# A change to a kernel

A Trainium2 kernel in raw Bass. Each change is traced through the code before it is run; then its result is given, and at the end why.

## The inputs

From the reference program:

~~~python
D_MODEL = 1024
BATCH = 1
SEQ = 512
DEPTH = 1
HEAD_DIM = D_MODEL // 16
RET_HEADS = 8
NSA_HEADS = 8
NSA_KV_GROUPS = 2
HEADS_PER_GROUP = NSA_HEADS // NSA_KV_GROUPS
RET_WIDTH = RET_HEADS * HEAD_DIM
NSA_WIDTH = NSA_HEADS * HEAD_DIM
MIX_WIDTH = RET_WIDTH + NSA_WIDTH
KV_WIDTH = NSA_KV_GROUPS * HEAD_DIM
RET_CHUNK = 128
RET_ROPE_BASE = 10000.0
NSA_ROPE_BASE = 500000.0
ROPE_DIM = HEAD_DIM // 4
CMP_BLOCK = 32
CMP_STRIDE = 16
CMP_HIDDEN = 256
SLC_BLOCK = 64
SLC_TOPK = 16
WINDOW = 512
NSA_QBLK = 64
NEG = -1e30
BIG = 1e9
EPS = 1e-6
SPLITS = (RET_WIDTH, RET_WIDTH, RET_WIDTH, RET_WIDTH, NSA_WIDTH, 6 * KV_WIDTH, 3 * NSA_HEADS, NSA_WIDTH)
PROJ_WIDTH = sum(SPLITS)
CHUNK = 64
HEAD_DIM_2 = 64
H_SB = 8
H_CH = 8
W_SB = H_SB * HEAD_DIM_2
W_CH = H_CH * HEAD_DIM_2
MIX_WIDTH_2 = W_SB + W_CH
LOOKBACK = 8
BAND = (LOOKBACK + 1) * CHUNK
REL_CLIP = 128
Q_BLOCK = 128
D_FF = 2816
PLE_DIM = 256
NEG_INF = -1e30
_drawn_inputs = setup_inputs
def setup_inputs(seed=0):
    out = dict(first_inputs(seed))
    for name, value in second_inputs(seed + 1).items():
        if name != "x":
            out[name + "_2"] = value
    return out
def setup_inputs(seed=0):
    import zlib
    import numpy as np
    out = dict(_drawn_inputs(seed))
    spreads = {}
    factors = {'g_post': 2.729,
     'cmp_pe_k': 8.0,
     'cmp_w1_k': 2.773,
     'cmp_w2_k': 2.838,
     'cmp_pe_v': 4.865,
     'rel_bias_2': 8.0,
     'g_ffn2_pre_2': 2.855,
     'g_ffn2_post_2': 4.161}
    for name, (base, spread) in spreads.items():
        noise = np.random.default_rng([zlib.crc32(name.encode()), seed]).standard_normal(out[name].shape)
        drawn = base * np.exp(spread * noise) if base else spread * noise
        out[name] = __import__('jax').numpy.asarray(drawn.astype(out[name].dtype))
    for name, factor in factors.items():
        out[name] = (out[name] * factor).astype(out[name].dtype)
    return out
~~~

## The kernel

This version passes the check below. Parts that the changes do not touch are left out, as marked.

~~~python
from contextlib import ExitStack
import numpy as np
import concourse.bass as bass
from concourse import mybir
P = 128
SEQ = 512
DM = 1024
KT = DM // P
TT = SEQ // P
HD = 64
NH = 8
FF = 2816
# ... lines 13 to 31 left out
D_P1, D_P2, D_F1, D_D1, D_P5, D_P6, D_F2, D_D2, D_PP, D_PG = 0, 32, 40, 84, 108, 132, 140, 184, 208, 210
# ... lines 33 to 42 left out
def build(nc, a):
    with ExitStack() as ctx:
        base = nc.sbuf_base
        base = (base + 63) // 64 * 64
        KB = 1024
        OFF_X = base
        OFF_U = OFF_X + 16 * KB
# ... lines 50 to 59 left out
        UL = at("UL", OFF_U + 16 * KB, [P, KT, SEQ], F32R)
# ... lines 61 to 78 left out
        MRH, MRL = hb("MRH", 0, [P, 4, SEQ], F32R), hb("MRL", 8, [P, 4, SEQ], F32R)
# ... lines 80 to 88 left out
        KPH, KPL = hb("KPH", 48, [P, 4, P], F32R), hb("KPL", 50, [P, 4, P], F32R)
        SCT = at("SCT", OFF_U + 4 * KB, [P, 2, SEQ])
        HIDT = hb("HIDT", 62, [P, 2, 2, 62])
        SCB = at("SCB", OFF_U, [P, TT, NH, 32])
        QAH, QAL = hb("QAH", 0, [P, 4, SEQ], F32R), hb("QAL", 8, [P, 4, SEQ], F32R)
        KAH, KAL = hb("KAH", 16, [P, 4, SEQ], F32R), hb("KAL", 24, [P, 4, SEQ], F32R)
        VAH, VAL = hb("VAH", 32, [P, 4, SEQ], F32R), hb("VAL", 40, [P, 4, SEQ], F32R)
        QBH, QBL = hb("QBH", 48, [P, 4, SEQ], F32R), hb("QBL", 56, [P, 4, SEQ], F32R)
        KBH, KBL = hb("KBH", 64, [P, 4, SEQ], F32R), hb("KBL", 72, [P, 4, SEQ], F32R)
        VBH, VBL = hb("VBH", 80, [P, 4, SEQ], F32R), hb("VBL", 88, [P, 4, SEQ], F32R)
        YA, YB = hb("YA", 0, [P, 4, SEQ]), hb("YB", 8, [P, 4, SEQ])
        SQA = hb("SQA", 16, [P, 4, SEQ])
        MBH, MBL = hb("MBH", 16, [P, 4, SEQ], F32R), hb("MBL", 24, [P, 4, SEQ], F32R)
        MAH = at("MAH", OFF_U, [P, 4, SEQ], F32R)
        MAL = at("MAL", OFF_U + 8 * KB, [P, 4, SEQ], F32R)
# ... lines 104 to 110 stand in the diff
        for n in range(2):
            KEPT[f"w{n}"] = tuple(at(f"KEPT_W{n}{part}", OFF_WH + (2 * n + part) * 4 * KB, [P, 1024], F32R) for part in range(2))
        TAIL_AT = ((0, 44), (3, 47), (6, 50), (9, 53), (12, 56), (16, 19), (22, 25), (28, 60))
        TAIL_H = [hb(f"TAIL_H{m}", kb, [P, TAIL], F32R) for m, (kb, _) in enumerate(TAIL_AT)]
        TAIL_L = [hb(f"TAIL_L{m}", kb, [P, TAIL], F32R) for m, (_, kb) in enumerate(TAIL_AT)]
        EP = hb("EP", 0, [P, KT, SEQ])
        YE = hb("YE", 32, [P, KT, SEQ])
        T = [at(f"T{n}", OFF_T + n * 2 * KB, [P, SEQ]) for n in range(12)]
        FC = [at(f"FC{n}", OFF_T + (4 + 2 * n) * 2 * KB, [P, 16, 2, NC]) for n in range(2)]
        AH = at("AH", OFF_WH, [P, 4, SEQ], F32R)
        AL = at("AL", OFF_WH + 8 * KB, [P, 4, SEQ], F32R)
        W_S = [at(f"W_S{n}", OFF_WH + (12 + 2 * n) * KB, [P, SEQ]) for n in range(2)]
        POSI = at("POSI", OFF_T + 11 * 2 * KB, [P, SEQ], I32)
        SQ = at("SQ", OFF_U + 16 * KB, [P, 2, SEQ])
        CROW = at("CROW", OFF_T + 4 * 2 * KB, [P, DM])
# ... lines 126 to 159 left out
        B = [nc.alloc_psum_tensor(f"B{n}", [P, SEQ], F32) for n in range(8)]
# ... lines 161 to 168 left out
        w_hi, w_lo, mm = sem("w_hi"), sem("w_lo"), sem("mm")
        class Chain:
            def __init__(self, eng, name):
                self.eng, self.sem, self.n = eng, sem(name), 0
            def done(self, ins):
# ... lines 174 to 183 left out
        def wait(eng, s, value):
            if value > 0:
                eng.wait_ge(*((s.sem, s.base + value) if isinstance(s, Event) else (s, value)))
        uses, last = {}, {}
        def use(phase, index, bank, event, value):
            uses[phase, index] = (bank, last.get(bank))
            last[bank] = (event, value)
        def plan_banks():
            n, gates = 0, 0
            for d in range(32):
                if P1_KIND[d] == ROT:
                    use("p1", d, n % 3, E["q_copy"], P1_ROT[d] + 1)
                elif P1_KIND[d] == GATE:
                    gates += 1
                    use("p1", d, n % 3, E["gates"], gates)
                elif P1_KIND[d] == CMP:
                    use("p1", d, n % 3, E["k_flat"], 8 * (d - 20 + 1))
                n += P1_KIND[d] != TOK
            for first, up, down, t, n0 in (("p2", "f1", "d1", 0, 0), ("p6", "f2", "d2", 4, FT)):
                if first == "p6":
# ... lines 204 to 210 stand in the diff
                for m in range(8):
                    use(down, m, DOWN_BANK[m], E["y_copy"], 8 * (t + 3) + SECOND_HALF.index(m) + 1)
            for m in range(8):
                use("pp", m, m % 4, E["ep"], m + 1)
            for n in range(16):
                use("pg", n, n % 4, E["pl_s"], n + 1)
        def mm3(out, lh, ll, rh, rl, start, stop, **kw):
            nc.tensor.matmul(out, lh, rh, start=start, stop=False, **kw)
            nc.tensor.matmul(out, lh, rl, start=False, stop=False, **kw)
            return nc.tensor.matmul(out, ll, rh, start=False, stop=stop, **kw)
        E = {n: Event(n) for n in (
            "silu_c converted ada_dot shift gain_cols x_sq angle sines x_stats x_ln x_rstd u_t u_hi u_lo "
            "y_copy y_sq y_sum y_st y_ln y_rstd y_t x_new nu_hi nu_lo n_sq n_sum n_st n_ln n_rstd half "
            "q_copy q_swap q_rot q_hi q_lo v_hi v_lo k_flat gates "
            "ret_s ret_p ret_hi ret_lo ret_pv gn_x gn_c gn_sq gn_g gn_v gn_ln gn_std gn_m gn_hi gn_lo "
# ... lines 226 to 230 left out
        pl_y, at_x, at_m, at_hi, at_lo = (Event(n) for n in "pl_y at_x at_m at_hi at_lo".split())
        f_g, f_s, f_u, f_h, f_hh, f_hl = (sem(n) for n in "f_g f_s f_u f_h f_hh f_hl".split())
        NSA = {n: Event("nsa_" + n) for n in "s max exp rec sc tr hi lo pv".split()}
        BAND = {n: Event("", NSA[n], 64) for n in "s max exp rec sc tr hi lo pv".split()}
        SBN = {n: Event("sbn_" + n) for n in "y sq sum st ln std m hi lo".split()}
        BDN = {n: Event("", SBN[n], {"y": 8, "st": 2, "sum": 2, "ln": 1, "std": 1}.get(n, 4)) for n in "y sq sum st ln std m hi lo".split()}
# ... lines 237 to 239 left out
        R_BANK = [B[3], B[4], B[5], B[6]]
# ... lines 241 to 256 left out
        def kept_weights(phase, m):
            return (TAIL_H[m], TAIL_L[m]) if phase in ("d1", "d2") else KEPT[KEPT_AT[phase][m]]
        PHASE_OF = {}
        for phase, d0 in (("p2", D_P2), ("d1", D_D1 + 16), ("p6", D_P6), ("d2", D_D2 + 16), ("pg", D_PG)):
            for m in range(8):
                PHASE_OF[d0 + m] = (phase, m)
# ... lines 263 to 274 left out
        def band_unit(h, i):
            L = (i + 1) * P
# ... lines 277 to 286 left out
        def _(sp):
            def load(d, slot):
                for d0 in (D_D1, D_D2):
                    if d0 <= d < d0 + 24:
                        part, m = divmod(d - d0, 8)
                        w = TAIL if part == 2 else 1024
                        sp.dma_start(RAW[:, slot, 0:w], a["stream"][d0 + 3 * m + part, :, 0:w]).then_inc(raw_here[slot], 16)
# ... lines 294 to 326 left out
        def _(pool):
# ... lines 328 to 343 left out
            pool.wait_ge(mm, D_P2)
            for kv in range(2):
                fetch(W1[:, kv, :, :], a["w1"][kv], w1_here)
# ... lines 347 to 349 left out
            scale_weights(NSA_UNITS, NSA)
# ... lines 351 to 386 left out
            pool.wait_ge(mm, D_P6)
            fetch(BIAS[:, :, :], a["bias"], bias_here)
            def drop_later(tile, done):
                done.mark(nc.gpsimd.affine_select(out=tile[:, 0:P], in_=tile[:, 0:P], pattern=[[1, P]],
# ... lines 391 to 404 left out
            scale_weights(BAND_UNITS, BAND)
            sum_heads(BDN)
# ... lines 407 to 418 left out
        def _(act):
# ... lines 420 to 426 left out
            def hi_of_weights(d):
                act.wait_ge(raw_here[d % SLOTS], 16 * (d // SLOTS + 1))
                if d in PHASE_OF:
                    phase, m = PHASE_OF[d]
                    hi = kept_weights(phase, m)[0]
                    if phase in ("d1", "d2"):
                        act.wait_ge(mm, d - m - (8 if m < 5 else 0))
                    f(hi[:, :], RAW[:, d % SLOTS, 0:hi.shape[1]], ACT.Copy).then_inc(w_hi, 1)
                else:
                    f(WH[:, d % SLOTS, :], RAW[:, d % SLOTS, :], ACT.Copy).then_inc(w_hi, 1)
# ... lines 437 to 440 left out
            def y_out(t, n, bank, Y, m=None):
                m = n if m is None else m
                y_square(t, n, bank[:, cols_of(t)])
                E["y_copy"].mark(f(Y[:, m, cols_of(t)], bank[:, cols_of(t)], ACT.Copy))
# ... lines 445 to 486 left out
            hi_of_weights(0)
# ... lines 488 to 491 left out
            hi_of_weights(1)
            hi_of_weights(2)
# ... lines 494 to 497 left out
            hi_of_weights(3)
            for d in range(32):
                if 4 <= d + 2 < 32:
                    hi_of_weights(d + 2)
# ... lines 502 to 508 left out
                bank = B[uses["p1", d][0]] if kind != TOK else None
# ... lines 510 to 526 left out
            for m in range(25):
                if 1 <= m < 17:
                    L = SEQ - P * ((m - 1) % 4)
# ... lines 530 to 568 left out
            def softmax_pairs(units, tag, ahead):
                N = len(units) // 2
                for m in range(N + 6):
# ... lines 572 to 579 left out
                    if m < N:
                        for s in range(2):
                            u = 2 * m + s
                            L, S = units[u]["L"], S_RING[u % 8]
                            wait(act, tag["max"], u + 1)
                            if units[u]["bias"] is None:
                                wait(act, tag["tr"], u - 7)
                                src, scale = S_BANK[u % 4], 1.0
                            else:
                                src, scale = S, -1.0
                            tag["exp"].mark(f(S[:, 0:L], src[:, 0:L], ACT.Exp, scale=scale,
                                              bias=NMAX[:, u % 8:u % 8 + 1], accum_out=SUMS[:, u % 8:u % 8 + 1]))
            def nsa_ahead(m):
                if m >= 12 and (m - 12) % 8 == 0:
                    j = (m - 12) // 8
                    for s in range(2):
                        wait(act, NSA["pv"], 16 * j + 15 + s)
                        wait(act, at_lo, (j // 2) * (1 + s))
                        at_x.mark(f(T[10 + s][pair_rows(j), :], B[s][0:HD, :], ACT.Copy))
                if m in (21, 37):
# ... lines 600 to 614 stand in the diff
                for m in range(8):
                    act.wait_ge(mm, d0 + m + 1)
                    if m == 0:
                        hi_of_weights(up)
                        hi_of_weights(up + 1)
                    elif m < 3:
                        hi_of_weights(up + m + 1)
                    y_out(t + 1, m, B[uses[phase, 8 + m][0]], Y_H)
                    for k in ((), (), (0,), (1, 2), (3, 4), (5, 6), (7,), ())[m]:
                        next_hi(t, k, scale)
                y_rms(t + 1)
            def mlp_up(d0, n0, t, scale):
                for k in range(KT):
                    next_hi(t, k, scale)
                    if k == 3:
# ... lines 630 to 632 left out
                for j in range(4):
                    if j >= 2:
                        hi_of_weights(d0 + j + 2)
# ... lines 636 to 641 left out
                c4 = d0 // 4
# ... lines 643 to 653 left out
            def mlp_down(d0, t, scale):
                table_set(EXP_LN_SET)
                for c in range(16):
                    hi_of_weights(d0 + c + 2)
# ... lines 658 to 660 left out
                for m in range(8):
                    if m + 2 < 8:
                        hi_of_weights(d0 + 16 + m + 2)
                    wait(act, E["half"], 4 * t + m + 1)
                    y_out(t, m, B[DOWN_BANK[m]], Y_U)
                hi_of_weights(d0 + 24)
                for n, m in enumerate(SECOND_HALF):
                    act.wait_ge(mm, d0 + 16 + n + 1)
# ... lines 669 to 671 left out
                    if n == 1:
                        hi_of_weights(d0 + 25)
                    for k in ((), (), (0,), (1, 2), (3,), (4, 5), (6,), (7,))[n]:
                        next_hi(t, k, scale)
                    if scale is None and n in (2, 4):
                        hi_of_weights(D_PG + n // 2 - 1)
            project_out("p2", D_P2, 0, VECS[:, V_F1PRE:V_F1PRE + 8], D_F1)
# ... lines 679 to 681 left out
            hi_of_weights(D_P5 + 2)
            for k in range(KT):
                next_hi(3, k, VECS[:, V_MPRE:V_MPRE + 8])
                if k == 1:
                    hi_of_weights(D_P5 + 3)
# ... lines 687 to 690 left out
            for c in range(24):
                d = D_P5 + c
                if 2 <= c < 22:
                    hi_of_weights(d + 2)
# ... lines 695 to 705 left out
            def head_out(tag, h, Y, done, count):
                p = h // 2
                wait(act, done, count)
# ... lines 709 to 712 left out
            def heads_rstd(tag, bank, tile):
                wait(act, tag["st"], 2)
                tag["ln"].mark(f(tile[:, :], bank[:, :], ACT.Ln, scale=1.0 / SEQ, bias=EPS))
                wait(act, tag["ln"], 1)
                tag["std"].mark(f(tile[:, :], tile[:, :], ACT.Exp, scale=-0.5))
            def heads_hi(tag, p, tiles, MH):
                wait(act, tag["m"], p + 1)
                tag["hi"].mark(f(MH[:, p, :], tiles[p % 2][:, :], ACT.Copy))
            table_set(EXP_LN_SET)
            for n in range(32 + 6):
                if 4 <= n < 36:
                    u = n - 4
                    L = P * (u % 4 + 1)
# ... lines 726 to 728 left out
                if 5 <= n < 37:
                    u = n - 5
                    L = P * (u % 4 + 1)
# ... lines 732 to 734 left out
                if n < 32:
                    L = P * (n % 4 + 1)
                    z = Z_RING[n % 4][:, 0:L]
                    wait(act, E["sb_m"], n + 1)
                    chain.done(f(z, z, ACT.Exp))
# ... lines 740 to 746 left out
                    E["sb_sph"].mark(f(SPH[:, o:o + L], SP_RING[u % 4][:, 0:L], ACT.Copy))
                if n >= 12 and n % 4 == 0:
                    h = (n - 12) // 4
                    if h < 7:
                        head_out(SBN, h, YA, E["sb_pv"], 4 * h + 4)
            head_out(SBN, 7, YA, E["sb_pv"], 32)
            def band_ahead(m):
                if m == 1:
                    heads_rstd(SBN, B[7], T[11])
                if m in (4, 6, 8, 10):
                    heads_hi(SBN, (m - 4) // 2, T[2:4], MAH)
                if m >= 8 and m % 4 == 0:
                    p = (m - 8) // 4
                    for s in range(2):
# ... lines 761 to 769 stand in the diff
            mlp_up(D_F2, 22, 5, VEC2[:, V2_F2PRE:V2_F2PRE + 8])
            mlp_down(D_D2, 6, None)
            for m in range(KT + 2):
                if m < KT:
                    if m % 4 == 3:
                        act.wait_ge(mm, D_PP + m // 4 + 1)
                    else:
                        wait(act, E["pp"], m - m // 4 + 1)
                    E["ep"].mark(f(EP[:, m, :], B[uses["pp", m][0]][:, :], ACT.Copy))
                if m == 1:
                    y_rms(7)
                if m >= 2:
                    next_hi(7, m - 2, None)
                if m in (4, 6, 8):
                    hi_of_weights(D_PG + m // 2)
            for n in range(17):
# ... lines 786 to 789 left out
                if n < 16:
                    m, t = n % 8, 8 + n // 8
                    if n < 3:
                        hi_of_weights(D_PG + 5 + n)
                    if n < 8:
                        wait(act, E["half"], 32 + n + 1)
# ... lines 796 to 798 left out
                    E["pl_s"].mark(f(T[m % 2][:, cols_of(t)], B[uses["pg", n][0]][:, cols_of(t)], ACT.Sigmoid))
# ... lines 800 to 805 left out
        def _(dve):
# ... lines 807 to 809 left out
            def lo_of_weights(d):
                dve.wait_ge(w_hi, d + 1)
                if d in PHASE_OF:
                    hi, lo = kept_weights(*PHASE_OF[d])
                    tt(lo[:, :], RAW[:, d % SLOTS, 0:hi.shape[1]], hi[:, :], ALU.subtract).then_inc(w_lo, 1)
                else:
                    tt(WL[:, d % SLOTS, :], RAW[:, d % SLOTS, :], WH[:, d % SLOTS, :], ALU.subtract).then_inc(w_lo, 1)
            def next_u(t, n, Y, gain, scale, last_stage=False):
# ... lines 818 to 825 left out
                if n >= 2 and not last_stage:
                    k = n - 2
                    wait(dve, E["nu_hi"], 8 * t + k + 1)
                    if scale is None:
                        E["nu_lo"].mark(tt(UL[:, k, h], X[:, k, h], UH[:, k, h], ALU.subtract))
                    else:
                        E["nu_lo"].mark(stt(UL[:, k, h], X[:, k, h], scale[:, k:k + 1], UH[:, k, h], ALU.mult, ALU.subtract))
            dve.wait_ge(pos_here, 16 * 2)
            chain.done(v.tensor_copy(T[10][:, :], POSI[:, :]))
            def reduced(r, q):
                chain.done(ts(q, r, 1.0 / TWO_PI, ROUND, ALU.mult, ALU.add))
                chain.done(ts(q, q, ROUND, None, ALU.subtract))
                for part in TWO_PI_PARTS:
                    chain.done(stt(r, q, -part, r, ALU.mult, ALU.add))
                E["angle"].mark(ts(r, r, PI, -PI, ALU.min, ALU.max))
            chain.done(ts(T[8][:, :], T[10][:, :], COLS[:, 0:1], None, ALU.mult))
            chain.done(ts(T[3][:, :], T[10][:, :], COLS[:, 1:2], None, ALU.mult))
# ... lines 843 to 848 left out
            def modulation(first, end):
                for m in range(first, end):
# ... lines 851 to 855 left out
                ins = tt(MOD[:, first:end], DOTS[:, first:end], VECS[:, V_BADA + first:V_BADA + end], ALU.add)
                E["shift"].mark(ins) if end <= KT else chain.done(ins)
            def u_low(k):
                wait(dve, E["u_hi"], k + 1)
                E["u_lo"].mark(stt(UL[:, k, :], X[:, k, :], MOD[:, k:k + 1], UH[:, k, :], ALU.add, ALU.subtract))
# ... lines 861 to 864 left out
            lo_of_weights(0)
# ... lines 866 to 869 left out
            for n in range(4):
# ... lines 871 to 873 left out
                if n == 0:
                    lo_of_weights(1)
                    lo_of_weights(2)
                u_low(2 * n)
                u_low(2 * n + 1)
            lo_of_weights(3)
            def finish_tables(n):
                wait(dve, E["sines"], 2 * n + 2)
                ts(T[2 * n + 1][:, :], T[2 * n + 1][:, :], COLS[:, 2:3], None, ALU.mult)
                chain.done(tt(T[2 * n][:, :], T[2 * n][:, :], T[2 * n][:, :], ALU.mult))
                chain.done(ts(T[2 * n][:, :], T[2 * n][:, :], -2.0, 1.0, ALU.mult, ALU.add))
            finish_tables(0)
            for d in range(32):
                if 4 <= d + 2 < 32:
                    lo_of_weights(d + 2)
# ... lines 889 to 897 left out
                if kind == CMP:
                    dve.wait_ge(mm, d + 1)
                    kv = d - 20
                    bank = B[uses["p1", d][0]]
# ... lines 902 to 918 left out
                if d in ROT_DONE:
# ... lines 920 to 924 left out
                    chain.done(tt(T[11][:, :], B[3][:, :], S[:, :], ALU.mult))
# ... lines 926 to 928 left out
            def compressed_keys_values():
                wait(dve, E["cmp_kv"], 1)
                for g in range(2):
                    rows = slice(64 * g, 64 * g + 64)
                    tt(KCF[rows, 1, 0:NC], B[6][rows, g * NC:(g + 1) * NC], T[2][rows, NC:SEQ:16], ALU.mult)
                    chain.done(tt(KCF[rows, 2, 0:NC], B[6][rows, 64 + g * NC:64 + (g + 1) * NC], T[3][rows, NC:SEQ:16], ALU.mult))
                    chain.done(tt(KCF[rows, 0, 0:NC], KCF[rows, 1, 0:NC], KCF[rows, 2, 0:NC], ALU.add))
# ... lines 936 to 947 left out
            for m in range(26):
# ... lines 949 to 952 left out
                if m < 16:
                    L = SEQ - P * (m % 4)
# ... lines 955 to 959 left out
                if 1 <= m < 17:
                    L = SEQ - P * ((m - 1) % 4)
# ... lines 962 to 969 left out
                if m == 17:
# ... lines 971 to 973 left out
                    chain.done(v.memset(HV4[:, :, :, :, :], 0.0))
                    for KP in (KPH, KPL):
                        chain.done(v.tensor_copy(KP[:, :, :], BD[:, :, :, :].rearrange("p g j e -> p (g j e)").rearrange("p (j c) -> p j c", j=4)))
# ... lines 977 to 981 left out
                if 13 <= m <= 25 and (m - 13) % 4 == 0:
                    p = (m - 13) // 4
                    wait(dve, E["gn_hi"], p + 1)
                    E["gn_lo"].mark(tt(MRL[:, p, :], GM[:, p, :], MRH[:, p, :], ALU.subtract))
# ... lines 986 to 991 left out
            chain.done(ins)
            mx, sm = STAT[:, 0:4, :], STAT[:, 4:8, :]
            chain.done(v.tensor_reduce(mx, SCB[:, :, :, :], AX.X, ALU.max))
            E["cmp_sub"].mark(tt(SCB[:, :, :, :], SCB[:, :, :, :], mx.unsqueeze(3).broadcast_to([P, TT, NH, 32]), ALU.subtract))
            wait(dve, E["cmp_exp"], 1)
            chain.done(v.tensor_reduce(sm, SCB[:, :, :, :], AX.X, ALU.add))
            chain.done(tt(SCB[:, :, :, :], SCB[:, :, :, :], over_heads(1, NH), ALU.mult))
            chain.done(v.reciprocal(sm, sm))
            chain.done(tt(sm, sm, GLS[:, :, 0:24:3], ALU.mult))
            E["cmp_p"].mark(tt(SCB[:, :, :, :], SCB[:, :, :, :], sm.unsqueeze(3).broadcast_to([P, TT, NH, 32]), ALU.mult))
            def softmax_pairs(units, tag, ahead):
                N = len(units) // 2
                for m in range(N + 6):
# ... lines 1005 to 1017 left out
                    if 3 <= m < N + 3:
                        for s in range(2):
# ... lines 1020 to 1022 left out
                            tag["lo"].mark(tt(AL2[:, u % 4, 0:(i + 1) * P], PT_BANK[s][:, 0:(i + 1) * P],
                                              AH2[:, u % 4, 0:(i + 1) * P], ALU.subtract))
                    if 1 <= m < N + 1:
                        for s in range(2):
                            u = 2 * (m - 1) + s
                            wait(dve, tag["exp"], u + 1)
                            tag["rec"].mark(v.reciprocal(RECS[:, u % 8:u % 8 + 1], SUMS[:, u % 8:u % 8 + 1]))
            def nsa_ahead(m):
                if m in (20, 36):
                    for s in range(2):
                        p = m // 36 + 2 * s
                        wait(dve, at_x, 4 * (m // 36) + 3 + s)
                        at_m.mark(tt(T[10 + s][:, :], T[10 + s][:, :], RG[:, 1, p, :], ALU.mult))
                if m in (21, 37):
                    for s in range(2):
# ... lines 1038 to 1049 stand in the diff
                wait(dve, E["y_rstd"], t + 1)
                for n in range(KT + 2):
                    next_u(t, n, Y_H, gain, scale)
                    if n < 8 and n % 2 == 0:
                        lo_of_weights(up + n // 2)
                wait(dve, E["y_rstd"], t + 2)
                for n in range(KT + 2):
                    next_u(t + 1, n, Y_H, gain, scale)
                wait(dve, E["n_rstd"], t + 2)
            def mlp_up(d0, n0):
                for j in range(4):
                    if j >= 2:
                        lo_of_weights(d0 + j + 2)
                    at_n = n0 + j // 2 + 1
                    dve.wait_ge(mm, d0 + j + 1)
# ... lines 1065 to 1074 left out
                with dve.Fori(1, 11) as i:
                    for j in range(4):
                        nxt = (j + 2) % 4
                        dve.wait_ge(w_hi, i * 4 + (d0 + j + 3))
                        tt(WL[:, nxt, :], RAW[:, nxt, :], WH[:, nxt, :], ALU.subtract).then_inc(w_lo, 1)
                        at_n = n0 + j // 2 + 1
                        dve.wait_ge(mm, i * 4 + (d0 + j + 1))
# ... lines 1082 to 1091 left out
            def mlp_down(d0, t, gain, scale):
                for c in range(22):
                    lo_of_weights(d0 + c + 2)
# ... lines 1095 to 1097 left out
                lo_of_weights(d0 + 24)
                wait(dve, E["y_rstd"], t + 1)
                for n in range(KT + 2):
                    next_u(t, n, Y_U, gain, scale)
                    if n == 2:
                        lo_of_weights(d0 + 25)
                    if scale is None and n in (4, 6):
                        lo_of_weights(D_PG + n // 2 - 2)
            wait(dve, E["gate_cols"], 1)
            project_out(D_P2, 0, GC, VECS[:, V_F1PRE:V_F1PRE + 8], D_F1)
            mlp_up(D_F1, 0)
            chain.done(ts(SC[:, :], VECS[:, V_F1POST:V_F1POST + 8], 0.5, None, ALU.mult))
            mlp_down(D_D1, 2, SC, VECS[:, V_MPRE:V_MPRE + 8])
            wait(dve, E["y_rstd"], 4)
            lo_of_weights(D_P5 + 2)
            for n in range(KT + 2):
                next_u(3, n, Y_U, SC, VECS[:, V_MPRE:V_MPRE + 8])
                if n == 3:
                    lo_of_weights(D_P5 + 3)
            wait(dve, E["n_rstd"], 4)
            n = 0
            for c in range(24):
                d = D_P5 + c
                if 2 <= c < 22:
                    lo_of_weights(d + 2)
# ... lines 1123 to 1133 left out
                else:
                    dve.wait_ge(mm, d + 1)
                    wait(dve, E["p5_lo"], n - 1)
                    q = stt(T[n % 2][:, :], B[uses["p5", n][0]][:, :], P5_SCALE[n], T[6][:, :], ALU.mult, ALU.mult)
# ... lines 1138 to 1141 left out
            for n in range(32 + 8):
                if n < 32:
                    L = P * (n % 4 + 1)
# ... lines 1145 to 1147 left out
                if 1 <= n < 33:
                    u = n - 1
                    L = P * (u % 4 + 1)
# ... lines 1151 to 1159 left out
                if 6 <= n < 38:
                    u = n - 6
                    L = P * (u % 4 + 1)
                    wait(dve, E["sb_hi"], u + 1)
                    E["sb_lo"].mark(tt(AL[:, u % 4, 0:L], P_RING[u % 4][:, 0:L], AH[:, u % 4, 0:L], ALU.subtract))
            def heads_scaled(tag, p, Y, gain, tile, tiles):
                wait(dve, tag["lo"], p - 1)
                tag["m"].mark(stt(tiles[p % 2][:, :], Y[:, p, :], VEC2[:, gain + p:gain + p + 1], tile[:, :], ALU.mult, ALU.mult))
            def heads_lo(tag, p, tiles, MH, ML):
                wait(dve, tag["hi"], p + 1)
                tag["lo"].mark(tt(ML[:, p, :], tiles[p % 2][:, :], MH[:, p, :], ALU.subtract))
            def band_ahead(m):
                if m in (3, 5, 7, 9):
                    wait(dve, SBN["std"], 1)
                    heads_scaled(SBN, (m - 3) // 2, YA, V2_SB, T[11], T[2:4])
                if m in (4, 6, 8, 10):
# ... lines 1176 to 1184 stand in the diff
                    heads_scaled(BDN, p, YB, V2_BAND, T[10], T[4:6])
                if p >= 1:
                    heads_lo(BDN, p - 1, T[4:6], MBH, MBL)
            project_out(D_P6, 4, VECS[:, V_MPOST:V_MPOST + 8], VEC2[:, V2_F2PRE:V2_F2PRE + 8], D_F2)
            mlp_up(D_F2, 22)
            chain.done(ts(SC[:, :], VEC2[:, V2_F2POST:V2_F2POST + 8], 0.5, None, ALU.mult))
            mlp_down(D_D2, 6, SC, None)
            wait(dve, E["y_rstd"], 8)
            for n in range(KT + 2):
                next_u(7, n, Y_U, SC, None)
                if n in (3, 5, 7):
                    lo_of_weights(D_PG + n // 2 + 1)
            PLE_GAIN = VEC2[:, V2_PLE:V2_PLE + 8]
            for n in range(16):
                m, h = n % 8, cols_of(n // 8)
                if n < 3:
                    lo_of_weights(D_PG + 5 + n)
# ... lines 1202 to 1213 left out
        def _(pe):
# ... lines 1215 to 1218 left out
            def y_stats(t):
                h = cols_of(t)
                wait(pe, E["y_sum"], 6 * t + 6)
                if t in (3, 7):
                    wait(pe, E["y_copy"], 8 * t + 8)
# ... lines 1224 to 1237 left out
            def bank_of(phase, n):
                bank, freed = uses[phase, n]
                if freed is not None:
                    wait(pe, *freed)
                return B[bank]
            def feature_chunk(d, out, uh, ul):
                pe.wait_ge(w_lo, d + 1)
                for k in range(KT):
                    ins = mm3(out[:, :], wtile(WH, d, k), wtile(WL, d, k), uh(k), ul(k), k == 0, k == KT - 1)
                ins.then_inc(mm, 1)
            def first_chunks(n):
                pe.wait_ge(w_lo, 1)
                keep_clock(20, WH[:, 0, 0:SEQ], B[7])
                for k in range(KT):
                    wait(pe, E["u_lo"], k + 1)
                    for d in range(n):
                        if k == 0:
                            pe.wait_ge(w_lo, d + 1)
                        ins = mm3(bank_of("p1", d)[:, :], wtile(WH, d, k), wtile(WL, d, k), UH[:, k, :], UL[:, k, :],
# ... lines 1257 to 1267 stand in the diff
                        between()
                    ks = slice(k * P, (k + 1) * P)
                    ins = mm3(out[:, h], hi[:, ks], lo[:, ks], uh(k)[:, h], ul(k)[:, h], k == 0, k == KT - 1)
                if done is mm:
                    ins.then_inc(mm, 1)
                elif done is not None:
                    done.mark(ins)
            def u_ready(t):
                return lambda k: wait(pe, E["nu_lo"], 8 * t + k + 1)
            def token_chunk(d, q, N):
                pe.wait_ge(w_lo, d + 1)
                for kk in range(2):
                    k = 2 * q + kk
                    for t in range(TT):
                        cols = slice(t * P, (t + 1) * P)
                        ins = mm3(B[4 + t][:, 0:N], UH[:, k, cols], UL[:, k, cols], wtile(WH, d, kk, N), wtile(WL, d, kk, N),
                                  k == 0, k == KT - 1)
                ins.then_inc(mm, 1)
            u_in = (lambda k: UH[:, k, :]), (lambda k: UL[:, k, :])
# ... lines 1287 to 1289 left out
            for d in range(32):
# ... lines 1291 to 1298 left out
                else:
                    out = bank_of("p1", d)
# ... lines 1301 to 1334 left out
            for m in range(22):
                if m < 16:
# ... lines 1337 to 1339 left out
                    done = score_pair([R_BANK[(2 * m + s) % 4][:, 0:L] for s in range(2)],
                                      [(KRH[pair_rows(s), p, cols], KRL[pair_rows(s), p, cols]) for s in range(2)],
                                      [(QRH[pair_rows(s), p, kj * P:], QRL[pair_rows(s), p, kj * P:]) for s in range(2)], True)
                    for ins in done:
                        E["ret_s"].mark(ins)
                if 2 <= m < 18:
                    p, kj = divmod(m - 2, 4)
                    L = SEQ - P * kj
# ... lines 1348 to 1389 left out
            def softmax_pairs(units, tag, ahead, first):
                N = len(units) // 2
                for m in range(N + 4):
                    ahead(m)
                    if m < N:
                        pair = units[2 * m:2 * m + 2]
                        L = pair[0]["L"]
                        outs = [S_BANK[(2 * m + s) % 4] for s in range(2)]
                        wait(pe, tag["max" if pair[0]["bias"] is not None else "exp"], 2 * m - 2)
# ... lines 1399 to 1401 left out
                    if 3 <= m < N + 3:
                        for s in range(2):
                            u = 2 * (m - 3) + s
                            wait(pe, tag["sc"], u + 1)
                            wait(pe, tag["lo"], u - 1)
# ... lines 1407 to 1410 left out
                    if m >= 4:
                        for s in range(2):
# ... lines 1413 to 1415 left out
                            started = first(m - 4, s)
                            wait(pe, tag["lo"], u + 1)
# ... lines 1418 to 1422 left out
                if m == 2:
                    wait(pe, E["cmp_p"], 1)
                    wait(pe, E["cmp_bd"], 8)
                    for g in range(2):
                        for i in range(TT):
                            ins = nc.tensor.transpose(PT_BANK[g][:, i * P:(i + 1) * P], SCB[:, i, 4 * g:4 * g + 4, :], IDENT)
                    E["cmp_t"].mark(ins)
                if m == 3:
                    wait(pe, E["cmp_tc"], 2)
                    wait(pe, E["gn_x"], 8)
            def nsa_first(m, s):
                if m % 8 == 0:
                    wait(pe, at_x, 2 * (m // 8 - 1) + s + 1)
                    mat(B[s][0:HD, :], BD[:, s, m // 8, :], PTC[:, s, :], start=True, stop=False, skip_group_check=True)
                return True
# ... lines 1438 to 1446 stand in the diff
            def mlp_up(phase, d0, n0, t):
                for j in range(4):
                    between = None
                    if j == 0:
                        between = lambda: y_stats(t + 1)
                    half_chunk(d0 + j, bank_of(phase, j), *u_in, t, None, between=between,
                               ready=u_ready(t) if j == 0 else None)
                n_stats(t)
                for j in range(4):
                    half_chunk(d0 + j, B[j], *u_in, t + 1, mm, ready=u_ready(t + 1) if j == 0 else None)
                    if j == 1:
                        n_stats(t + 1)
                with pe.Fori(1, 11) as i:
                    for j in range(4):
                        pe.wait_ge(w_lo, i * 4 + (d0 + j + 1))
                        pe.wait_ge((f_g, f_u)[j % 2], i * 2 + (n0 + j // 2 - 1))
                        for k in range(KT):
                            ins = mm3(B[j][:, :], wtile(WH, j, k), wtile(WL, j, k), UH[:, k, :], UL[:, k, :], k == 0, k == KT - 1)
                        ins.then_inc(mm, 1)
            def mlp_down(phase, d0, t, hidden):
                wait(pe, E["y_rstd"], t)
                wait(pe, E["n_rstd"], t)
                for part in range(2):
                    for m in range(8):
                        d = d0 + 8 * part + m
                        pe.wait_ge(w_lo, d + 1)
                        out = bank_of(phase, m) if part == 0 else B[DOWN_BANK[m]]
# ... lines 1474 to 1476 left out
                            ins = mm3(out[:, :], wtile(WH, d, k), wtile(WL, d, k), HH[:, 8 * part + k, :], HL[:, 8 * part + k, :],
                                      part == 0 and k == 0, False, skip_group_check=True)
                        ins.then_inc(mm, 1)
                pe.wait_ge(f_hl, hidden + FT)
                for n in range(16):
                    m, h = SECOND_HALF[n - 8] if n >= 8 else n, cols_of(n // 8)
                    hi, lo = kept_weights(phase, m)
                    pe.wait_ge(w_lo, d0 + 16 + m + 1)
                    if n >= 8:
                        wait(pe, E["y_copy"], 8 * t + m + 1)
                    for k in range(FT - 16):
                        ks = slice(k * P, (k + 1) * P)
                        if n == 9 and k == 5:
                            wait(pe, E["y_copy"], 8 * t + 9)
                            y_stats(t)
# ... lines 1492 to 1501 stand in the diff
                half_chunk(D_P5 + j, bank_of("p5", j), *u_in, 2, None, ready=u_ready(2) if j == 0 else None,
                           between=(lambda: y_stats(3)) if j == 0 else None)
            n_stats(2)
            for j in range(4):
                half_chunk(D_P5 + j, B[j], *u_in, 3, mm, ready=u_ready(3) if j == 0 else None)
                if j == 1:
                    n_stats(3)
            n = 4
            for c in range(4, 24):
                d = D_P5 + c
                if P5_KIND[c] == TOK:
                    if c == 8:
                        wait(pe, E["rt"], 1)
                    if c == 20:
                        wait(pe, E["p5_vlo"], 4)
                    token_chunk(d, c % 4, 512)
                else:
                    out = bank_of("p5", n)
# ... lines 1520 to 1526 left out
            def heads_stats(tag, bank):
                wait(pe, tag["sum"], 2)
                tag["st"].mark(mat(bank[:, :], ONES, SQA[:, 2, :], start=True, stop=False))
                wait(pe, tag["sq"], 4)
                tag["st"].mark(mat(bank[:, :], ONES, SQA[:, 3, :], start=False, stop=True))
            for n in range(32 + 7):
# ... lines 1533 to 1535 left out
                if n < 32:
                    h, kj = n // 4, 3 - n % 4
                    rows, cols = pair_rows(h), slice(kj * P, (kj + 1) * P)
                    L = SEQ - P * kj
# ... lines 1540 to 1544 left out
                if 3 <= n < 35:
                    u = n - 3
                    h, kj = u // 4, 3 - u % 4
                    L = SEQ - P * kj
# ... lines 1549 to 1559 left out
                    o = slice(h * HD, (h + 1) * HD)
                    wait(pe, E["sb_lo"], u + 1)
                    wait(pe, SBN["y"], h - 1)
                    E["sb_pv"].mark(mm3(B[h % 2][0:HD, kj * P:], VAH[:, kj, o], VAL[:, kj, o],
                                        AH[:, u % 4, 0:SEQ - P * kj], AL[:, u % 4, 0:SEQ - P * kj], kj == 3, kj == 0,
                                        skip_group_check=True))
            wait(pe, E["sb_p"], 32)
            def band_ahead(m):
                if m == 1:
                    heads_stats(SBN, B[7])
                if m == 3:
                    wait(pe, SBN["ln"], 1)
            def band_first(m, s):
                if m % 4 == 0:
                    wait(pe, BDN["y"], 2 * (m // 4 - 1) + s + 1) if m else wait(pe, SBN["y"], 7 + s)
# ... lines 1575 to 1586 stand in the diff
            for c in range(2):
                d = D_PP + c
                pe.wait_ge(w_lo, d + 1)
                for m in range(4 * c, 4 * c + 4):
                    out = bank_of("pp", m)
                    for k in range(2):
                        n = 2 * (m % 4) + k
                        ins = mm3(out[:, :], wtile(WH, d, n), wtile(WL, d, n), PTH[:, k, :], PTL[:, k, :], k == 0, k == 1)
                    ins.then_inc(mm, 1) if m % 4 == 3 else E["pp"].mark(ins)
                    if m == 1:
                        y_stats(7)
            for n in range(16):
                m = n % 8
                half_chunk(D_PG + m, bank_of("pg", n), *u_in, 6 + n // 8, E["half"] if n < 8 else mm,
                           ready=u_ready(6 + n // 8) if m == 0 else None,
                           between=(lambda: y_stats(8)) if n == 8 else None)
            y_stats(9)
def constants():
# ... lines 1605 to 1616 left out
    inv = lambda base, half: np.power(np.float32(base), -np.arange(half, dtype=np.float32) / half)
# ... lines 1618 to 1625 left out
    decay = np.where(q >= k, np.exp(np.maximum(q - k, 0) * log_g), 0.0) * SCALE
# ... lines 1627 to 1640 left out
def layout(inp):
    w_in, w_in2 = inp["w_in"][0], inp["w_in_2"][0]
    pair = np.r_[0:8, 16:40, 8:16, 40:64]
    heads = lambda first, order, perm: np.concatenate([first + HD * h + perm for h in order])
# ... lines 1645 to 1669 left out
    return {
# ... lines 1671 to 1678 left out
        "w1": np.stack([inp[n][0].reshape(16, P, HID).transpose(1, 0, 2) for n in ("cmp_w1_k", "cmp_w1_v")]),
# ... lines 1680 to 1696 left out
~~~

## The check

Each version is built for the chip and then run in the instruction-level simulator with its race detector on. The run must end, and the outputs must be finite and agree with the reference within bounds. A version can fail by a data race, a semaphore race, a deadlock, NaN or inf, wrong values, a read of memory that it has not written, or a refusal by the build. The simulator fills memory that was never written with NaN and refuses most reads of bytes that still belong to an earlier tile.

## Change 1, to the kernel above

~~~diff
--- before.py
+++ after.py
@@ -104,7 +104,7 @@
         BIAS = at("BIAS", OFF_U + 16 * KB, [P, NH, SEQ])
         SPH = at("SPH", OFF_U, [P, 2048], F32R)
         SPL = at("SPL", OFF_U + 8 * KB, [P, 2048], F32R)
-        KEPT_AT = {"p2": (16, 24, 32, 40, 64, 72, 80, 88), "p6": ("w0", "w1", 0, 8, 32, 40, 64, 72),
+        KEPT_AT = {"p2": (16, 24, 64, 72, 80, 32, 40, 88), "p6": ("w0", "w1", 64, 72, 0, 8, 32, 40),
                    "pg": (88, 64, 16, 24, 48, 56, 72, 80)}
         KEPT = {kb: (hb(f"KEPT_H{kb}", kb, [P, 1024], F32R), hb(f"KEPT_L{kb}", kb + 4, [P, 1024], F32R))
                 for kb in (0, 8, 16, 24, 32, 40, 48, 56, 64, 72, 80, 88)}
@@ -204,7 +204,7 @@
                     for n in range(16):
                         use("p5", n, n % 4, E["p5_q"], n + 1)
                 for n in range(16):
-                    use(first, n, n % 4, E["y_copy"], 8 * t + n + 1)
+                    use(first, n, (n + 2) % 4, E["y_copy"], 8 * t + n + 1)
                 for j in range(4):
                     use(up, j, j, None, 0)
                     last[j] = ((f_g, f_u)[j % 2], n0 + FT)
@@ -600,15 +600,17 @@
                     for s in range(2):
                         wait(act, at_m, 2 * (m // 37) + s + 1)
                         at_hi.mark(f(UH[:, 4 + m // 37 + 2 * s, :], T[10 + s][:, :], ACT.Copy))
-                if m == 33:
-                    hi_of_weights(32)
-                    hi_of_weights(33)
+                if m in (29, 31):
+                    hi_of_weights(D_P2 + (m - 29) // 2)
+                if m == 35:
+                    hi_of_weights(D_P2 + 2)
+                    hi_of_weights(D_P2 + 3)
             softmax_pairs(NSA_UNITS, NSA, nsa_ahead)
             def project_out(phase, d0, t, scale, up):
                 table_set(EXP_LN_SET)
                 for m in range(8):
-                    if m + 2 < 8:
-                        hi_of_weights(d0 + m + 2)
+                    if m + 4 < 8:
+                        hi_of_weights(d0 + m + 4)
                     wait(act, E["half"], 4 * t + m + 1)
                     y_out(t, m, B[uses[phase, m][0]], Y_H)
                 y_rms(t)
@@ -761,9 +763,12 @@
                         head_out(BDN, 2 * p + s, YB, BAND["pv"], 8 * p + 7 + s)
                 if m == 16:
                     hi_of_weights(D_P6)
+                if m == 19:
+                    hi_of_weights(D_P6 + 1)
+                    hi_of_weights(D_P6 + 2)
             softmax_pairs(BAND_UNITS, BAND, band_ahead)
-            heads_rstd(BDN, B[3], T[10])
-            hi_of_weights(D_P6 + 1)
+            hi_of_weights(D_P6 + 3)
+            heads_rstd(BDN, B[6], T[10])
             for p in range(4):
                 heads_hi(BDN, p, T[4:6], MBH)
             project_out("p6", D_P6, 4, VEC2[:, V2_F2PRE:V2_F2PRE + 8], D_F2)
@@ -1038,12 +1043,13 @@
                         p = m // 37 + 2 * s
                         wait(dve, at_hi, 2 * (m // 37) + s + 1)
                         at_lo.mark(tt(UL[:, 4 + p, :], T[10 + s][:, :], UH[:, 4 + p, :], ALU.subtract))
-                if m == 34:
-                    lo_of_weights(32)
-                    lo_of_weights(33)
+                if m in (30, 32):
+                    lo_of_weights(D_P2 + (m - 30) // 2)
+                if m in (35, 37):
+                    lo_of_weights(D_P2 + 2 + (m - 35) // 2)
             softmax_pairs(NSA_UNITS, NSA, nsa_ahead)
             def project_out(d0, t, gain, scale, up):
-                for m in range(2, 8):
+                for m in range(4, 8):
                     lo_of_weights(d0 + m)
                 if t == 0:
                     dve.wait_ge(x_again, 32)
@@ -1176,9 +1182,12 @@
                     heads_lo(SBN, (m - 4) // 2, T[2:4], MAH, MAL)
                 if m == 17:
                     lo_of_weights(D_P6)
+                if m == 19:
+                    lo_of_weights(D_P6 + 1)
+                    lo_of_weights(D_P6 + 2)
             dve.wait_ge(bias_here, 16)
             softmax_pairs(BAND_UNITS, BAND, band_ahead)
-            lo_of_weights(D_P6 + 1)
+            lo_of_weights(D_P6 + 3)
             wait(dve, BDN["std"], 1)
             for p in range(5):
                 if p < 4:
@@ -1257,11 +1266,11 @@
                                   k == 0, k == KT - 1)
                         if k == KT - 1:
                             ins.then_inc(mm, 1)
-            def half_chunk(d, out, uh, ul, t, done, ready=None, between=None):
+            def half_chunk(d, out, uh, ul, t, done, ready=None, between=None, tiles=range(KT)):
                 h = cols_of(t)
                 hi, lo = kept_weights(*PHASE_OF[d]) if d in PHASE_OF else (WH[:, d % SLOTS, :], WL[:, d % SLOTS, :])
                 pe.wait_ge(w_lo, d + 1)
-                for k in range(KT):
+                for k in tiles:
                     if ready is not None:
                         ready(k)
                     if between is not None and k == 5:
@@ -1438,9 +1447,15 @@
             wait(pe, E["gn_ln"], 4)
             wait(pe, E["cmp_sc"], 2)
             softmax_pairs(NSA_UNITS, NSA, nsa_ahead, nsa_first)
-            def project_out(phase, d0, t, uh, ul, first=None):
-                for m in range(8):
-                    half_chunk(d0 + m, bank_of(phase, m), uh, ul, t, E["half"], ready=first if m == 0 else None)
+            def project_out(phase, d0, t, uh, ul, bank_free, then, ready):
+                for m in range(4):
+                    bank_free(m)
+                    half_chunk(d0 + m, bank_of(phase, m), uh, ul, t, None, tiles=range(4))
+                then()
+                for m in range(4):
+                    half_chunk(d0 + m, B[uses[phase, m][0]], uh, ul, t, E["half"], ready=ready if m == 0 else None, tiles=range(4, KT))
+                for m in range(4, 8):
+                    half_chunk(d0 + m, bank_of(phase, m), uh, ul, t, E["half"])
                 for m in range(8):
                     half_chunk(d0 + m, bank_of(phase, 8 + m), uh, ul, t + 1, mm,
                                between=(lambda: y_stats(t)) if m == 0 else None)
@@ -1492,10 +1507,12 @@
                         ins = mm3(B[DOWN_BANK[m]][:, h], hi[:, ks], lo[:, ks], HH[:, 16 + k, h], HL[:, 16 + k, h],
                                   False, k == FT - 17, skip_group_check=True)
                     E["half"].mark(ins) if n < 8 else ins.then_inc(mm, 1)
-            wait(pe, at_lo, 4)
             wait(pe, E["gn_lo"], 4)
             project_out("p2", D_P2, 0, lambda k: MRH[:, k, :] if k < 4 else UH[:, k, :],
-                        lambda k: MRL[:, k, :] if k < 4 else UL[:, k, :])
+                        lambda k: MRL[:, k, :] if k < 4 else UL[:, k, :],
+                        bank_free=lambda m: wait(pe, NSA["exp"], 62) if m < 2 else wait(pe, at_x, 5 + m),
+                        then=lambda: None,
+                        ready=lambda k: wait(pe, at_lo, {4: 1, 5: 3, 6: 3, 7: 4}[k]))
             mlp_up("f1", D_F1, 0, 0)
             mlp_down("d1", D_D1, 2, 0)
             for j in range(4):
@@ -1575,12 +1592,11 @@
                 return False
             pe.wait_ge(bias_here, 16)
             softmax_pairs(BAND_UNITS, BAND, band_ahead, band_first)
-            heads_stats(BDN, B[3])
             wait(pe, SBN["lo"], 4)
-            wait(pe, BDN["std"], 1)
-            wait(pe, BDN["y"], 8)
             project_out("p6", D_P6, 4, lambda k: (MAH if k < 4 else MBH)[:, k % 4, :], lambda k: (MAL if k < 4 else MBL)[:, k % 4, :],
-                        first=lambda k: None if k < 4 else wait(pe, BDN["lo"], k - 3))
+                        bank_free=lambda m: wait(pe, BAND["max"], 30) if m < 2 else wait(pe, BDN["y"], 5 + m),
+                        then=lambda: heads_stats(BDN, B[6]),
+                        ready=lambda k: wait(pe, BDN["lo"], k - 3))
             mlp_up("f2", D_F2, FT, 4)
             mlp_down("d2", D_D2, 6, FT)
             wait(pe, E["pt_lo"], 1)
~~~

### Trace

1. The hunks, in order.
 - `KEPT_AT` reorders the p2 and p6 positions; the set of offsets stays the same.
 - `use(first, n, (n + 2) % 4, ...)` rotates the project_out banks: n=0..3 get B2, B3, B0, B1.
 - ScalarE, NSA: hi of chunks 32 to 35 moves to m=29, 31, 35, 35; `project_out` then runs four ahead.
 - ScalarE, band: hi of D_P6+1 and +2 at m=19, +3 after the loop; the band statistics are read from B6.
 - VectorE: lo at m=30, 32, 35, 37; `range(4, 8)`; band lo at 17, 19, 19, then +3.
 - TensorE: `half_chunk` gains `tiles`; `project_out` opens four groups on k=0..3 and finishes them later. The waits before p2 and p6 become `bank_free`, `then` and `ready`.

2. Are chunks converted once each, in order? p2 ScalarE: 32 (m=29), 33 (m=31), 34 and 35 (m=35), then `m + 4 < 8` gives 36..39. VectorE: (30-30)//2=0, (32-30)//2=1, 2+(35-35)//2=2, 2+(37-35)//2=3, then 4..7. The NSA loop runs `range(N + 6)`. With 64 units N=32, so m reaches 37 and the last conversion runs. p6: D_P6, +1, +2, +3, then +4..+7 on both engines. w_hi and w_lo counts stay monotone.

3. Does reading four ahead starve RAW? `hi_of_weights(35)` at m=35 needs slot 35%4=3, last held by 31, whose lo was made in p1. Hi of 34 needs 30. In project_out m=0, hi(36) needs slot 0, held by 32, with lo at m=30. In p6 hi(144) needs 140, with lo at m=17. The `sp` gating lines are left out, but no slot needs a conversion that comes later.

4. Do the NSA waits form a cycle? VectorE m=35 waits `w_hi` 35, supplied by ScalarE at m=35. VectorE m=37 waits 36, also from ScalarE m=35. ScalarE m=36 waits `NSA["pv"]` 63 and 64; TensorE issues those before project_out. Then at_x 7 and 8, at_m 3 and 4, at_hi 3 and 4, and at_lo 3 and 4 follow in turn. TensorE's first halves need w_lo 36, which needs none of TensorE's project_out work. No cycle appears.

5. Which banks do the first p2 groups take? m=0 and 1 write B2 and B3 after `wait(pe, NSA["exp"], 62)`. Units 60 and 61 use S_BANK[0] and S_BANK[1]. The S_BANK definition is not printed; the new wait fits it if those are B2 and B3. The score loop itself waits exp 2m-2 before it reuses the banks of units 2m-4 and 2m-3, so exp is the release. m=2 waits at_x 7, m=3 at_x 8. At j=3 the marks are s=0 (B0) seventh and s=1 (B1) eighth, so each wait covers its bank.

6. Are the operands of tiles 4..7 ready? VectorE marks at m=21 p=0 then p=2, and at m=37 p=1 then p=3. So at_lo 1, 2, 3, 4 mean UL tiles 4, 6, 5, 7. The dictionary waits 1 for k=4, 3 for k=5, 3 for k=6, 4 for k=7. Each is enough, and at_lo waits at_hi, which covers UH. Tiles 0..3 use MRH/MRL, covered by `wait(pe, E["gn_lo"], 4)`.

7. Does splitting a group lose partial sums? `half_chunk` starts at k==0 and stops at k==KT-1, so the first pass opens and the second closes. The Trainium skill's PSUM page says that `first_mm` clears bits over the bank it writes. The four open groups sit in B2, B3, B0, B1, one each, and the inserted statistics go to B6. No second start touches an open bank. n=4 reuses B2 after y_copy 8t+1 through `bank_of`. The second pass uses `B[uses[phase, m][0]]`, the same banks.

8. E["half"] is marked only by the second passes and m=4..7: eight marks, as ScalarE's 4*t+m+1 expects. The `between` at k==5 is passed only with the default tiles, so `y_stats` is still issued. The up phase gets last[] of B0..B3 from n=14, 15, 12, 13, all y_copy counts that will occur.

9. p6 banks: `BAND["max"]` 30 covers units 28 and 29 on S_BANK[0] and [1]. The band score loop uses max with 2m-2, so max is the release there. `BDN["y"]` 7 and 8 match heads 6 (B0) and 7 (B1); `band_first` likewise takes y as the release.

10. Is B6 free for `heads_stats(BDN, B[6])`? If B6 is a PT bank, its readers are hi and lo. The last pv waits `tag["lo"], u + 1` = 32 and lo comes after hi, so both readers are finished. ScalarE's Ln on B6 waits st 2. TensorE's second pass waits `BDN["lo"]`, downstream of std, so later writers are behind that read; the dropped std wait is replaced.

11. Does p6 deadlock? First halves need w_lo D_P6+4. ScalarE issues hi(D_P6+3) before `heads_rstd`, and VectorE issues its lo before waiting std. TensorE then runs `heads_stats`, which frees both. Had either conversion followed the statistics there would be a cycle; it does not.

12. What lies under the early p6 weights? D_P6+2 is at 64..72, over KBH 64..72. ScalarE writes at m=19, after exp of unit 31, which needs max 32 and hence the last score. D_P6+3 at 72..80 lies over KBL and is later still. D_P6+1's low part is OFF_WH+12..16 KB, over W_S. If W_S is in S_RING, its last transpose is at m=18 and VectorE's lo there waits hi, hence the transpose, before m=19. The high part, 8..12 KB, shows no printed band reader.

13. Later p6 chunks: +4 at 0..8 lies over YA, whose scaled reads end before SBN hi, in ScalarE's m=10. +5 at 8..16 lies over YB, written after `heads_hi` for p=3 and half 17. 32 and 40 come after halves 18 and 19, when every band pv is done. MBH and MBL at 16..32 are untouched.

14. What lies under the early p2 weights? 16 and 24 are written at m=29 and 31, earlier than the old m=33, and 64 and 72 at m=35, before ScalarE's wait on pv 64. The NSA queries, values and AH2 are declared in lines left out. At m=35 exp 64 has been issued, so queries or keys there would be dead; a value or AH2 buffer would not be. AH2 is shared with the band phase, where 48..96 holds QB, KB and VB, so it can hardly sit at 64..80. The fate of 16..32 at m=29 cannot be closed from printed lines, though nothing printed conflicts.

15. Weighing: every printed wait count and bank matches its producer, the order admits no cycle, and the open groups stay in separate banks. The riskiest new access is the early conversion into 16..32 and 64..80 during NSA; if a live buffer lies there, a data race would come first. For the printed p6 counterpart, the line that closes it is `wait(act, tag["max"], u + 1)` before the exp of unit 31. The forecast is a pass.

Verdict before the run: it passes the check (chance of passing: 77 in 100).

### Result

The version passed the check.

## Why change 1 passed

A near version failed with a data race:

~~~text
RaceCondition: Single-core race (core 0)
READ(KEPT_W10_140) without proper synchronization with prior op WRITE(WH_56) which is Activation instruction #912, but this READ is only synchronized with Activation instructions through #905.
Prior Instruction I-3287 : ACT Activation wait:S[raw_here2]>=576 out=[dt.float32r@WH_56_set+2048:[[4096, 128], [1, 1024]]] in=[dt.float32@RAW_55_set+2048:[[4096, 128], [1, 1024]], 0, 1, 0] func=ActivationFunctionType.Copy  update:S[w_hi]++1
[cut]
~~~

From that version to this one:

~~~diff
--- before.py
+++ after.py
@@ -105,5 +105,5 @@
         SPH = at("SPH", OFF_U, [P, 2048], F32R)
         SPL = at("SPL", OFF_U + 8 * KB, [P, 2048], F32R)
-        KEPT_AT = {"p2": (16, 24, 64, 72, 80, 32, 40, 88), "p6": ("w0", 64, 72, "w1", 0, 8, 32, 40),
+        KEPT_AT = {"p2": (16, 24, 64, 72, 80, 32, 40, 88), "p6": ("w0", "w1", 64, 72, 0, 8, 32, 40),
                    "pg": (88, 64, 16, 24, 48, 56, 72, 80)}
         KEPT = {kb: (hb(f"KEPT_H{kb}", kb, [P, 1024], F32R), hb(f"KEPT_L{kb}", kb + 4, [P, 1024], F32R))
~~~

The near version broke the reuse of weight memory, through `KEPT_AT`. `KEPT_W1`'s high part starts at `OFF_WH` + 8 KB, which are the bytes of `WH` slot 2; `KEPT_W0` covers slots 0 and 1. In the second half of p6, ScalarE refills `WH` for the next phase: `act.wait_ge(mm, d0 + m + 1)`, then `hi_of_weights(up)` and `hi_of_weights(up + 1)` at m=0, and `hi_of_weights(up + m + 1)` at m=1 and 2.

With D_P6 = 132 and D_F2 = 140, chunk 142 goes into slot 2 after mm 134, which means that chunks 132 and 133 have been read for the last time. This version gives 133 "w1", so the wait covers it; 132 with "w0" is covered by mm 133, and slot 3 by mm 135.

The near version put "w1" fourth, so chunk 135, whose last read ends at mm 136, held it. The message shows the write: slot 2 at offset 2048, with `raw_here2` at 576 = 16 × 36, hence chunk 142. The read of `KEPT_W10` is likely chunk 135's second half. The rule, from code and message: an overwrite by another engine must wait for the last reader of those bytes.

On a chip. No chip run of this version is shown, and a pass in the simulator leaves that open.

The trace in hindsight. The forecast was right, but the deciding check was not made: no step follows `WH` slots 0 to 3 being refilled for the next phase under "w0" and "w1". Steps 12 and 13 trace only the p6 writes into kept places.

One sentence of step 3 is false: "In p6 hi(144) needs 140, with lo at m=17". D_P6 is 132, so the fifth p6 chunk is 136 and needs 132.

Step 10 rests on a guess that B6 is a transpose bank, step 12 on W_S being in S_RING, and step 14 on unseen NSA buffers. The pass settles for the simulator that those early writes and B6 do not collide.

To carry over. When an order of shared weight places changes, check each place against the next phase's writes into the same bytes: the count that write waits for must cover the last reader of the chunk now placed there.
